# A change to a kernel

A Trainium2 kernel in Tile. Each change is traced through the code before it is run; then its result is given, and at the end why.

## The inputs

From the reference program:

~~~python
D_MODEL = 1024
BATCH = 1
SEQ = 1024
DEPTH = 2
POOL_WINDOWS = (2, 4, 8, 16)
N_POOL_GROUPS = 4
POOL_GROUP_DIM = D_MODEL // 16
POOL_WIDTH = N_POOL_GROUPS * POOL_GROUP_DIM
HEAD_DIM = 64
N_Q_HEADS = D_MODEL // 128
N_KV_HEADS = 2
GROUP = N_Q_HEADS // N_KV_HEADS
Q_WIDTH = N_Q_HEADS * HEAD_DIM
KV_WIDTH = N_KV_HEADS * HEAD_DIM
WINDOW = 128
ROT_DIM = HEAD_DIM // 4
ROPE_THETA = 500000.0
CONV_WIDTH = D_MODEL // 4
CONV_K = 3
N_BRANCHES = 3
IN_WIDTH = POOL_WIDTH + Q_WIDTH + 2 * KV_WIDTH + 3 * CONV_WIDTH + N_BRANCHES * D_MODEL
D_FF = ((8 * D_MODEL // 3 + 127) // 128) * 128
FFN_K = 3
ALPHA = (2 * DEPTH) ** 0.25
BETA = (8 * DEPTH) ** -0.25
LN_EPS = 1e-5
MASK_VALUE = -1e30
kernel_name = "hybrid_pool_swa_shortconv_deepnorm"
_drawn_inputs = setup_inputs
def setup_inputs(seed: int = 0) -> dict:
    key = jax.random.key(seed)
    ks = jax.random.split(key, 20)
    nrm = lambda k, shape, scale: jax.random.normal(k, shape, jnp.float32) * scale
    x = nrm(ks[0], (BATCH, SEQ, D_MODEL), 1.0)
    offset = jax.random.randint(ks[1], (BATCH, 1), 0, 1024, dtype=jnp.int32)
    positions = offset + jnp.arange(SEQ, dtype=jnp.int32)[None, :]
    return {
        "x": x,
        "positions": positions,
        "w_in": nrm(ks[2], (DEPTH, D_MODEL, IN_WIDTH), D_MODEL ** -0.5),
        "w_pool": nrm(ks[3], (DEPTH, N_POOL_GROUPS, POOL_GROUP_DIM, POOL_GROUP_DIM), POOL_GROUP_DIM ** -0.5),
        "pool_scale": 1.0 + nrm(ks[4], (DEPTH, POOL_WIDTH), 0.1),
        "attn_sinks": nrm(ks[5], (DEPTH, N_Q_HEADS), 0.5),
        "conv_w": nrm(ks[6], (DEPTH, CONV_K, CONV_WIDTH), CONV_K ** -0.5),
        "w_branch_a": nrm(ks[7], (DEPTH, POOL_WIDTH, D_MODEL), POOL_WIDTH ** -0.5),
        "w_branch_b": nrm(ks[8], (DEPTH, Q_WIDTH, D_MODEL), Q_WIDTH ** -0.5),
        "w_branch_c": nrm(ks[9], (DEPTH, CONV_WIDTH, D_MODEL), CONV_WIDTH ** -0.5),
        "w_o": nrm(ks[10], (DEPTH, D_MODEL, D_MODEL), BETA * D_MODEL ** -0.5),
        "ln1_g": 1.0 + nrm(ks[11], (DEPTH, D_MODEL), 0.02),
        "ln1_b": nrm(ks[12], (DEPTH, D_MODEL), 0.02),
        "w_up": nrm(ks[13], (DEPTH, D_MODEL, 2 * D_FF), D_MODEL ** -0.5),
        "ffn_conv_w": nrm(ks[14], (DEPTH, FFN_K, 2 * D_FF), FFN_K ** -0.5),
        "w_down": nrm(ks[15], (DEPTH, D_FF, D_MODEL), BETA * D_FF ** -0.5),
        "ln2_g": 1.0 + nrm(ks[16], (DEPTH, D_MODEL), 0.02),
        "ln2_b": nrm(ks[17], (DEPTH, D_MODEL), 0.02),
    }
def setup_inputs(seed=0):
    import zlib
    import numpy as np
    out = dict(_drawn_inputs(seed))
    spreads = {}
    factors = {'attn_sinks': 163.298, 'w_branch_b': 2.807}
    for name, (base, spread) in spreads.items():
        noise = np.random.default_rng([zlib.crc32(name.encode()), seed]).standard_normal(out[name].shape)
        drawn = base * np.exp(spread * noise) if base else spread * noise
        out[name] = __import__('jax').numpy.asarray(drawn.astype(out[name].dtype))
    for name, factor in factors.items():
        out[name] = (out[name] * factor).astype(out[name].dtype)
    return out
~~~

## The kernel

This version passes the check below. Parts that the changes do not touch are left out, as marked.

~~~python
import itertools
import math
from contextlib import ExitStack
import numpy as np
import concourse.bass as bass
import concourse.tile as tile
from concourse import mybir
from concourse.masks import make_identity
F32 = mybir.dt.float32
F32R = mybir.dt.float32r
I32 = mybir.dt.int32
AF = mybir.ActivationFunctionType
ALU = mybir.AluOpType
AX = mybir.AxisListType
P = 128
S = 1024
D = 1024
DEPTH = 2
HALF = 512
NKP = 4
D_FF = 2816
NFF = D_FF // P
NBLK = S // P
NJ = NFF // 2
LATE = 8
STATIONARY = ("A11", "A12", "S2", "S1", "S3", "S4", "A22")
WINDOWS = (2, 4, 8, 16)
ALPHA = (2 * DEPTH) ** 0.25
LN_EPS = 1e-5
MASK_VALUE = -1e30
SCALE = 64 ** -0.5
C_CONV, C_PSC, C_FFN = 0, 6, 8
NPAR = 8 + 3 * 2 * NFF
K_COR, K_INVW, K_LAST, K_INVF = 0, 32, 34, 36
NCST = 37
WARM = 20
MAGIC = 1.5 * 2.0 ** 23
# ... lines 38 to 46 left out
class Trunk:
    def __init__(self, ctx, tc, ins, out):
        self.tc, self.nc, self.ins, self.out = tc, tc.nc, ins, out
        pool = lambda name, bufs, **kw: ctx.enter_context(tc.tile_pool(name=name, bufs=bufs, **kw))
        self.cp = pool("consts", 1)
        self.sb = pool("sb", 1)
        self.ps = pool("ps", 1, space=bass.MemoryType.PSUM)
        self.dram = pool("dram", 1, space=bass.MemoryType.DRAM)
        self.n = 0
    BUFS = {"X": 14, "t": 6, "s": 3, "pt": 3, "q": 1, "ql": 1, "ws": 3, "w": 6}
    def name(self, tag):
        self.n += 1
        return f"{tag}_{self.n}"
    def new(self, shape, dtype, tag):
        return self.sb.tile(shape, dtype, tag=tag, name=self.name(tag), bufs=self.BUFS[tag])
    def small(self, cols, tag, bufs=4):
        return self.sb.tile([P, cols], F32, tag=tag, name=self.name(tag), bufs=bufs)
    def bank(self):
        return self.ps.tile([P, HALF], F32, tag="b", name=self.name("b"), bufs=8)
    def split(self, hi, lo, src, e_hi="scalar", e_lo="vector"):
        if e_hi == "scalar":
            self.nc.scalar.copy(hi, src)
        else:
            self.nc.vector.tensor_copy(hi, src)
        eng = self.nc.gpsimd if e_lo == "gpsimd" else self.nc.vector
        return eng.tensor_tensor(lo, src, hi.bitcast(F32), op=ALU.subtract)
    def weight(self, src, cols=1024, parts=1):
        st = self.new([P, 1024], F32, "ws")
        hi = self.new([P, 1024], F32R, "w")
        lo = self.new([P, 1024], F32R, "w")
# ... lines 77 to 80 left out
        return hi, lo
    def product(self, out, pairs, start=True, stop=True, more=False):
        n = len(pairs)
        for i, (wh, wl, xh, xl) in enumerate(pairs):
            self.nc.tensor.matmul(out, wh, xh, start=start and i == 0, stop=False, skip_group_check=more)
            self.nc.tensor.matmul(out, wh, xl, start=False, stop=False, skip_group_check=more)
            self.nc.tensor.matmul(out, wl, xh, start=False, stop=stop and i == n - 1, skip_group_check=more)
    def urgent(self):
        return self.tc.high_priority(offset=900)
    def pending(self, n=1):
        for _ in range(min(n, len(self.pend))):
            self.pend.pop(0)()
    def constants(self):
        nc, cp = self.nc, self.cp
        self.mask = self.new([P, 256], F32, "q")
        nc.gpsimd.memset(self.mask, 0.0)
        nc.gpsimd.affine_select(out=self.mask[:], in_=self.mask[:], pattern=[[1, 256]],
                                compare_op=ALU.is_gt, fill=MASK_VALUE, base=0, channel_multiplier=-1)
        nc.gpsimd.affine_select(out=self.mask[:], in_=self.mask[:], pattern=[[-1, 256]],
                                compare_op=ALU.is_ge, fill=MASK_VALUE, base=P, channel_multiplier=1)
        self.mask_r = cp.tile([P, 2, 256], F32R, name="mask_r")
        for i in range(2):
            nc.vector.tensor_copy(self.mask_r[:, i, :], self.mask[:])
        self.ident_r = cp.tile([P, P], F32R, name="ident_r")
        nc.vector.tensor_copy(self.ident_r[:], self.ident[:])
        self.cst = cp.tile([P, NCST], F32, name="cst")
        nc.scalar.dma_start(self.cst[:], self.ins["cst"])
        self.eps = cp.tile([P, 1], F32, name="eps")
        nc.vector.memset(self.eps, LN_EPS)
        self.hpi = cp.tile([P, 1], F32, name="hpi")
        nc.vector.memset(self.hpi, math.pi / 2)
    def parameters(self):
        self.par, self.sink = [], []
        for l in range(DEPTH):
            par = self.cp.tile([P, NPAR], F32, name=f"par{l}")
            self.nc.sync.dma_start(par[:], self.ins["par"][l])
            sink = self.cp.tile([P, 2, 8], F32, name=f"sink{l}")
            self.nc.sync.dma_start(sink[:, 0, :], self.ins["sinks"][l:l + 1, :].partition_broadcast(P))
            self.nc.vector.tensor_scalar(sink[:, 1, :], sink[:, 0, :], -1.0, None, op0=ALU.mult)
            self.par.append(par)
            self.sink.append(sink)
    def rope_tables(self):
        nc = self.nc
        pos = self.new([P, 64], I32, "q")
        src = self.ins["positions"].rearrange("o (c j) -> (o c) j", j=64)
        for f in range(8):
            nc.scalar.dma_start(pos[f * 16:(f + 1) * 16, :], src)
        work = self.new([P, 5, 64], F32, "ql")
        ang, turns, tab = work[:, 0, :], work[:, 1, :], work[:, 2:5, :]
        nc.vector.tensor_copy(ang, pos[:])
        nc.vector.tensor_scalar(ang, ang, self.cst[:, K_INVF:K_INVF + 1], None, op0=ALU.mult)
        nc.vector.tensor_scalar(turns, ang, 1.0 / (2 * math.pi), MAGIC, op0=ALU.mult, op1=ALU.add)
        nc.vector.tensor_scalar(turns, turns, MAGIC, None, op0=ALU.subtract)
        for c in two_pi_parts():
            nc.vector.scalar_tensor_tensor(ang, turns, -c, ang, op0=ALU.mult, op1=ALU.add)
        pi = float(np.nextafter(np.float32(math.pi), np.float32(0)))
        nc.vector.tensor_scalar(ang, ang, pi, -pi, op0=ALU.min, op1=ALU.max)
        nc.scalar.activation(tab[:, 0, :], ang, AF.Abs)
        nc.scalar.activation(tab[:, 0, :], tab[:, 0, :], AF.Sin, scale=-1.0, bias=self.hpi[:])
        nc.scalar.activation(tab[:, 1, :], ang, AF.Sin)
        nc.vector.tensor_scalar(tab[:, 2, :], tab[:, 1, :], -1.0, None, op0=ALU.mult)
        rows = self.dram.tile([3, 8, S], F32, name="rope_rows")
        for i in range(3):
            nc.scalar.dma_start(rows[i].rearrange("f (c j) -> (f c) j", j=64), tab[:, i, :])
        cos = self.new([P, S], F32, "t")
        sin = self.new([P, S], F32, "t")
        nc.vector.memset(cos, 1.0)
        nc.vector.memset(sin, 0.0)
        for base in (0, 64):
            for half in range(2):
                lo = base + 8 * half
                nc.scalar.dma_start(cos[lo:lo + 8, :], rows[0])
                nc.scalar.dma_start(sin[lo:lo + 8, :], rows[2 - half])
        self.tables = self.dram.tile([2, P, S], F32, name="rope_tables")
        nc.scalar.dma_start(self.tables[0], cos[:])
        nc.scalar.dma_start(self.tables[1], sin[:])
    def new_blocks(self, names):
        for b in names:
            self.xc[b] = [self.new([P, 4, HALF], F32R, "X") for _ in range(2)]
    def first_loads(self):
        nc = self.nc
        self.xc = {}
        self.new_blocks(("B11", "B21"))
        w0 = self.new([P, 1024], F32, "ws")
        src = self.ins["w_in"][0, 0]
        def w(c, e_lo):
            nc.sync.dma_start(w0[:, c * HALF:(c + 1) * HALF], src[:, c * HALF:(c + 1) * HALF])
            return self.made(w0[:, c * HALF:(c + 1) * HALF], e_lo)
        f = {}
# ... lines 170 to 205 left out
    def stats(self, z, halves=(0, 1), st=None):
        st = st or self.sb.tile([P, 2, 6], F32, tag="st", name=self.name("st"), bufs=4)
        for c in halves:
            self.nc.vector.bn_stats(st[:, c, :], z[:, c * HALF:(c + 1) * HALF])
        return st
    def norm(self, z, g, b, last="gpsimd", st=None, then=None):
        nc = self.nc
        st = st or self.stats(z)
        mv = self.small(2, "mv")
        nc.vector.bn_aggr(mv[:], st[:])
        sd = self.small(1, "sd")
        nc.scalar.activation(sd[:], mv[:, 1:2], AF.Sqrt, bias=self.eps[:])
        r = self.small(1, "r")
        nc.vector.reciprocal(r[:], sd[:])
        ve = self.small(1, "ve")
        nc.vector.tensor_scalar(ve[:], mv[:, 1:2], LN_EPS, None, op0=ALU.add)
        nc.vector.scalar_tensor_tensor(ve[:], ve[:], r[:], r[:], op0=ALU.mult, op1=ALU.mult)
        nc.vector.tensor_scalar(ve[:], ve[:], -0.5, 1.5, op0=ALU.mult, op1=ALU.add)
        nc.vector.tensor_tensor(r[:], r[:], ve[:], op=ALU.mult)
        if last in ("halves", "shared"):
            nc.vector.scalar_tensor_tensor(z[:], z[:], mv[:, 0:1], g[:], op0=ALU.subtract, op1=ALU.mult)
            for c in range(2):
                cs = slice(c * HALF, (c + 1) * HALF)
                if c and last == "shared":
                    nc.scalar.mul(z[:, cs], z[:, cs], r[:])
                    nc.gpsimd.tensor_tensor(z[:, cs], z[:, cs], b[:, cs], op=ALU.add)
                else:
                    nc.vector.scalar_tensor_tensor(z[:, cs], z[:, cs], r[:], b[:, cs], op0=ALU.mult, op1=ALU.add)
                if then:
                    then(cs)
            return
        nc.vector.scalar_tensor_tensor(z[:], z[:], mv[:, 0:1], g[:], op0=ALU.subtract, op1=ALU.mult)
        nc.scalar.mul(z[:], z[:], r[:])
        getattr(nc, last).tensor_tensor(z[:], z[:], b[:], op=ALU.add)
    def turn(self, name, src, i):
        ps = self.bank()
        for k in range(4):
            self.nc.tensor.transpose(ps[:, k * P:(k + 1) * P], src[:, k * P:(k + 1) * P], self.ident[:])
        hi, lo = (x[:, :, i * P:(i + 1) * P] for x in self.xc[name])
        with self.tc.high_priority(offset=300):
            self.split(hi, lo, ps[:].rearrange("p (k c) -> p k c", c=P))
    def to_first(self, y, i, spill):
        if i == 0:
            self.new_blocks(("B11", "B21"))
        self.nc.scalar.dma_start(spill, y[:])
        self.turn("B11", y[:, :HALF], i)
        self.turn("B21", y[:, HALF:], i)
    def to_second(self, x, y, i, spill):
        nc = self.nc
        if i == 0:
            self.new_blocks(("T2", "T1", "T3", "T4", "B22"))
        nc.scalar.dma_start(spill, y[:])
        v = self.new([P, 2, HALF], F32, "w")
        w = self.new([P, 2, HALF], F32, "w")
        t1, t2, t3, t4 = v[:, 0, :], v[:, 1, :], w[:, 0, :], w[:, 1, :]
        with self.tc.high_priority(offset=300):
            nc.vector.tensor_tensor(t1, y[:, :HALF], x[:, :HALF], op=ALU.subtract)
            nc.gpsimd.tensor_tensor(t3, y[:, HALF:], y[:, :HALF], op=ALU.subtract)
            nc.vector.tensor_tensor(t2, y[:, HALF:], t1, op=ALU.subtract)
            nc.vector.tensor_tensor(t4, t2, x[:, HALF:], op=ALU.subtract)
        for name, s in (("T1", t1), ("T2", t2), ("B22", y[:, HALF:]), ("T3", t3), ("T4", t4)):
            self.turn(name, s, i)
    def gains(self, l, i, tag="t"):
        g = self.new([P, D], F32, tag)
        b = self.new([P, D], F32, tag)
        self.nc.sync.dma_start(g[:], self.ins["ln"][l, i, 0:1, :].partition_broadcast(P))
        self.nc.sync.dma_start(b[:], self.ins["ln"][l, i, 1:2, :].partition_broadcast(P))
        return g, b
    def rotate(self, c, cos, sin):
        nc = self.nc
        swp = self.new([P, S], F32, "pt")
        nc.scalar.copy(swp[:], c[:])
        for base in (0, 64):
            nc.scalar.dma_start(swp[base:base + 8, :], c[base + 8:base + 16, :])
            nc.scalar.dma_start(swp[base + 8:base + 16, :], c[base:base + 8, :])
        nc.vector.tensor_tensor(c[:], c[:], cos[:], op=ALU.mult)
        nc.vector.tensor_tensor(swp[:], swp[:], sin[:], op=ALU.mult)
        nc.vector.tensor_tensor(c[:], c[:], swp[:], op=ALU.add)
        return self.parts(swp, c)
    def parts(self, hi, c):
        hi, lo = hi[:].bitcast(F32R), c[:].bitcast(F32R)
        self.split(hi, lo, c[:], "scalar", "gpsimd")
        return hi, lo
    def windows(self, u, i):
        nc, cst = self.nc, self.cst
        ping = [self.new([P, S], F32, "pt") for _ in range(2)]
        cur, steps = u, 2 + 2 * i
        for s in range(steps):
            d = 1 << s
            nxt = ping[s % 2]
            c = cst[:, K_LAST + i:K_LAST + i + 1] if s == steps - 1 else 1.0
            nc.scalar.copy(nxt[:, :d], cur[:, :d])
            nc.vector.scalar_tensor_tensor(nxt[:, d:], cur[:, :S - d], c, cur[:, d:], op0=ALU.mult, op1=ALU.add)
            cur = nxt
        nc.vector.tensor_tensor(cur[:, :16], cur[:, :16], cst[:, K_COR + 16 * i:K_COR + 16 * i + 16], op=ALU.mult)
        nc.vector.scalar_tensor_tensor(u[:], cur[:], cst[:, K_INVW + i:K_INVW + i + 1], u[:],
                                       op0=ALU.mult, op1=ALU.subtract)
    def project(self, l, tables, first):
        nc = self.nc
        st = {}
        def kv(k, v):
            st["tab"] = tables()
            hi, lo = self.rotate(k, *st["tab"])
            for n in range(2):
                own, other = slice(64 * n, 64 * n + 64), slice(64 - 64 * n, P - 64 * n)
                self.store(1, self.kd[n, own], hi[own])
                self.store(1, self.kd[n, other], lo[own])
            def keys_first():
                for c in range(2):
                    pt = self.bank()
                    for i in range(4):
                        b = 4 * c + i
                        nc.tensor.transpose(pt[:, i * P:(i + 1) * P], v[:, b * P:(b + 1) * P], self.ident[:])
                    t = self.new([P, 2, HALF], F32, "pt")
                    t = t[:].bitcast(F32R)
                    self.split(t[:, 0], t[:, 1], pt[:])
                    self.store(1, self.vd[:, :, c * HALF:(c + 1) * HALF].rearrange("a p c -> p a c"), t)
            self.todo.append((self.pairs + 1, keys_first))
        def qq(i):
            def then(*c):
                for j in range(2):
                    for n, x in enumerate(self.rotate(c[j], *st["tab"])):
                        self.store(1, self.qd[:, :, n, 2 * i + j, :].rearrange("b c q -> c b q"),
                                   x.rearrange("c (b q) -> c b q", q=P))
            return then
        def gated_conv(i):
            def then(xc, gc):
                w = lambda k: self.par[l][:, C_CONV + 3 * i + k:C_CONV + 3 * i + k + 1]
                nc.vector.tensor_tensor(xc[:], xc[:], gc[:], op=ALU.mult)
                y = st["y", i] = self.new([P, S], F32, "pt")
                nc.scalar.mul(y[:], xc[:], w(2))
                for k in (1, 0):
                    d = 2 - k
                    nc.vector.scalar_tensor_tensor(y[:, d:], xc[:, :S - d], w(k), y[:, d:], op0=ALU.mult, op1=ALU.add)
            return then
        def operand(n, hi, c):
            for i, x in enumerate(self.parts(hi, c)):
                self.store(1, self.opd[n, :, i], x)
        def gate_b(*c):
            for i in range(2):
                nc.vector.tensor_tensor(c[i][:], c[i][:], st["y", i][:], op=ALU.mult)
                operand(i, st["y", i], c[i])
        def pooled(*c):
            for i in range(2):
                self.windows(c[i], i)
                def mapped(i=i):
                    wh, wl = self.weight(self.ins["w_pool"][l, i], P)
                    hi, lo = (self.new([P, S], F32R, "pt") for _ in range(2))
                    self.split(hi[:], lo[:], c[i][:], "scalar", "gpsimd")
                    for h in range(2):
                        cs = slice(h * HALF, (h + 1) * HALF)
                        po = self.bank()
                        self.product(po[:], [(wh[:, :P], wl[:, :P], hi[:, cs], lo[:, cs])])
                        nc.scalar.mul(c[i][:, cs], po[:], self.par[l][:, C_PSC + i:C_PSC + i + 1])
                    operand(2 + i, self.new([P, S], F32, "pt"), c[i])
                self.todo.append((self.pairs + 2 + i, mapped))
        def gate(n):
            def then(*c):
                for i in range(2):
                    nc.scalar.activation(c[i][:], c[i][:], AF.Sigmoid)
                    self.store(1, self.gates[2 * n + i], c[i][:])
            return then
        gates = [gate(n) for n in range(12)]
        thens = gates[:2] + [kv, qq(0), qq(1), gates[2], gated_conv(0), gated_conv(1), gate_b, gates[3], pooled] + gates[4:]
        made, second = first or (None, None)
        if second:
            self.pend.append(lambda: None)
            self.pend.append(lambda: (second(), self.rope_tables(), self.parameters()))
        self.run_pairs([self.pair([self.ins["w_in"][l, 2 * n + i] for i in range(2)], True, then,
                                  made if n == 0 else None) for n, then in enumerate(thens)])
    def queries(self, b, n):
        q = self.new([P, 2, 4, P], F32R, "t")
        for h in range(2):
            self.nc.gpsimd.dma_start(q[64 * h:64 * h + 64], self.qd[b, 64 * n:64 * n + 64])
        return q
    def scores(self, l, b, n):
        nc = self.nc
        qs = self.qs.pop((b, n))
        nk = 256 if b else P
        k0 = (b + 1) * P - nk
        p = self.new([P, 4, 256], F32, "s")
        m = self.small(4, "m")
        pss = []
        for jj in range(2):
            ps = self.bank()
            v = ps[:].rearrange("p (a b) -> p a b", a=2)[:, :, 0:nk]
            nc.tensor.matmul(v, self.ident_r[:], self.mask_r[:, :, 256 - nk:], start=True, stop=False,
                             skip_group_check=True)
            for j in range(2):
                for part in range(2):
                    nc.tensor.matmul(v[:, j], qs[:, part, 2 * jj + j, :], self.ks[:, n, k0:k0 + nk], start=False,
                                     stop=part == 1, skip_group_check=True)
            nc.vector.tensor_reduce(m[:, 2 * jj:2 * jj + 2], v, axis=AX.X, op=ALU.max)
            pss.append(v)
        sink, turned = (self.sink[l][:, i, 4 * n:4 * n + 4] for i in range(2))
        nc.vector.scalar_tensor_tensor(m[:], m[:], -SCALE, turned, op0=ALU.mult, op1=ALU.min)
# ... lines 402 to 404 left out
        for j in range(4):
            nc.scalar.activation(p[:, j, 0:nk], pss[j // 2][:, j % 2], AF.Exp, bias=m[:, j:j + 1], scale=SCALE,
                                 accum_out=den[:, j:j + 1])
        nc.scalar.activation(es[:], es[:], AF.Exp)
# ... lines 409 to 412 left out
        return p, nk
    def flip(self, b, p, nk):
        pairs = []
        for kb in range(nk // P):
# ... lines 417 to 423 left out
        return pairs
    def attend(self, b, n, pairs):
        own, cols = slice(64 * n, 64 * n + 64), slice(b % 4 * P, b % 4 * P + P)
        po = self.bank()
        self.product(po[:], [(self.vs[:, 0, blk * P:(blk + 1) * P], self.vs[:, 1, blk * P:(blk + 1) * P],
                              t[:, 0, :], t[:, 1, :]) for blk, t in pairs])
        hi, lo = (x[own, :, cols] for x in self.ob[b // 4])
        self.split(hi, lo, po[own, :].rearrange("p (a b) -> p a b", a=4))
    def gated(self, out, sig, pairs):
        ps = self.bank()
        self.product(ps[:], pairs)
        self.nc.vector.tensor_tensor(out, sig, ps[:], op=ALU.mult)
    def merge(self, l):
# ... lines 437 to 441 left out
        def weights(name, d):
            w[name, d] = self.weight(self.ins[name][l, d])
        self.ks, self.vs = big(), big()
        nc.gpsimd.dma_start(self.ks[:], self.kd.rearrange("n p c -> p n c"))
        self.qs = {steps[0]: self.queries(*steps[0])}
        oc = [big(), big()]
        for i in range(2):
            nc.gpsimd.dma_start(oc[i][:], self.opd[i])
        weights("w_ac", 0)
        self.qs[steps[1]] = self.queries(*steps[1])
        nc.gpsimd.dma_start(self.vs[:], self.vd.rearrange("n p c -> p n c"))
        self.flush(True)
        merged = [self.new([P, 2, S], F32, "X")]
        oa = [big(), big()]
        for i in range(2):
            nc.gpsimd.dma_start(oa[i][:], self.opd[2 + i])
        self.ob = [[self.new([P, 4, HALF], F32R, "X") for _ in range(2)]]
        merged += [self.new([P, 2, S], F32, "X") for _ in range(3)]
        self.ob.append([self.new([P, 4, HALF], F32R, "X") for _ in range(2)])
        m = lambda e: merged[e // 2][:, e % 2]
        def sig(n, cs=slice(0, S)):
            t = self.new([P, S], F32, "t")
            sync.dma_start(t[:, cs], self.gates[n][:, cs])
            return t
        def unit(a, e):
# ... lines 467 to 509 left out
    def output(self, l, merged):
        nc = self.nc
        self.xc = {}
        zs = [None] * 8
        for h in range(2):
# ... lines 515 to 519 left out
            for eh in range(2):
                groups = [(0, 1), (2, 3)] if h and eh else [(0, 1, 2, 3)]
                for group in groups:
                    acc = {}
                    for kp in range(NKP):
# ... lines 525 to 531 left out
                        for t in group:
# ... lines 533 to 535 left out
                            self.product(acc[t][:], [
                                (mt[kp][:, 0, k, ts], mt[kp][:, 1, k, ts], wh[:, k * HALF:(k + 1) * HALF],
                                 wl[:, k * HALF:(k + 1) * HALF]) for k in range(2)], kp == 0, kp == NKP - 1)
                        if (kp or eh) and group[0] == 0:
                            self.pending()
                    for t in group:
                        z = zs[4 * h + t][:, eh * HALF:(eh + 1) * HALF]
                        nc.vector.scalar_tensor_tensor(z, z, ALPHA, acc[t][:], op0=ALU.mult, op1=ALU.add)
                    if eh:
                        for i in group:
                            t = 4 * h + i
                            self.norm(zs[t], g, b, "vector" if h else "gpsimd")
                            self.pend.append((lambda t=t, i=i: self.to_second(zs[i], zs[t], i, self.spill1[t])) if h else
                                             (lambda t=t, i=i: self.to_first(zs[t], i, self.spill1[t])))
    def made(self, src, e_lo="vector"):
        t = self.new([P, 2, HALF], F32R, "w")
        self.split(t[:, 0, :], t[:, 1, :], src, "scalar", e_lo)
        return t[:, 0, :], t[:, 1, :]
    def store(self, delay, dst, src):
        self.later.append((self.pairs + delay, dst, src))
    def flush(self, all=False):
        for n, dst, src in [x for x in self.later if all or x[0] <= self.pairs]:
            self.nc.sync.dma_start(dst, src if src.dtype == F32 else src.bitcast(F32))
        self.later = [] if all else [x for x in self.later if x[0] > self.pairs]
    def pair(self, srcs, parity, then, made=None):
        nc = self.nc
        st = {}
        lo, hi = slice(0, HALF), slice(HALF, 1024)
        flat = lambda x: x.rearrange("p (q c) -> p q c", c=P) if parity else x
        part = lambda x, h: (x[:].rearrange("p (q two c) -> p two q c", two=2, c=P)[:, h] if parity
                             else x[:, h * HALF:(h + 1) * HALF])
        def load(i):
            w = self.new([P, 1024], F32, "ws")
            nc.sync.dma_start(w[:], srcs[i])
            return w
        def run(ps, a, b, fresh, end):
            wh, wl = a
            xh, xl = self.xc[b]
            self.product(ps, [(wh[:, k * P:(k + 1) * P], wl[:, k * P:(k + 1) * P], xh[:, k], xl[:, k])
                              for k in range(4)], fresh, end, True)
        def begin():
# ... lines 577 to 582 left out
            st["a"] = a
            run(a[:], w11, "B11", True, False)
            u = st["u"] = self.new([P, 2, HALF], F32, "s")
            nc.scalar.copy(u[:, 0, :], a[:])
            run(b[:], w12, "B21", True, True)
            st["c"] = [self.new([P, S], F32, "t") for _ in range(2)]
            nc.vector.tensor_tensor(part(st["c"][0], 0), flat(u[:, 0, :]), flat(b[:]), op=ALU.add)
        def rest():
            a, (ca, cb), u = st["a"], st["c"], st["u"]
            a11, a12 = st["w0"][:, lo], st["w0"][:, hi]
            w1 = load(1)
            a21, a22 = w1[:, lo], w1[:, hi]
            self.flush()
            sub = lambda out, x, y: nc.gpsimd.tensor_tensor(out, x, y, op=ALU.subtract)
            s1 = self.new([P, HALF], F32, "ql")
            nc.gpsimd.tensor_tensor(s1[:], a21, a22, op=ALU.add)
            sub(a21, a11, a21)
            sub(a11, s1[:], a11)
            w2 = self.made(a11)
# ... lines 602 to 606 left out
            c, d = self.bank(), self.bank()
            run(a[:], w2, "T2", False, False)
            nc.scalar.copy(u[:, 1, :], a[:])
            run(c[:], w1, "T1", True, False)
# ... lines 611 to 622 left out
        return begin, rest
    def run_pairs(self, pairs):
        pairs[0][0]()
        self.pending()
        pairs[1][0]()
        self.pending(len(self.pend))
        pairs[0][1]()
        pairs[1][1]()
        for begin, rest in pairs[2:-2]:
            begin()
            self.due()
            rest()
        for part in (0, 1):
            for p in pairs[-2:]:
                p[part]()
                self.due()
    def due(self):
        for n, f in [x for x in self.todo if x[0] <= self.pairs]:
            f()
        self.todo = [x for x in self.todo if x[0] > self.pairs]
    def activated(self, l, f, ca, cb):
        nc, par = self.nc, self.par[l]
        t = []
        for i, c in enumerate((ca, cb)):
            j = f + i * NFF
            w = lambda k: par[:, C_FFN + 3 * j + k:C_FFN + 3 * j + k + 1]
            y = self.new([P, S], F32, "q" if i else "pt")
            nc.scalar.mul(y[:], c[:], w(2))
            for k in (1, 0):
                d = 2 - k
                nc.vector.scalar_tensor_tensor(y[:, d:], c[:, :S - d], w(k), y[:, d:], op0=ALU.mult, op1=ALU.add)
            t.append(y)
        h = t[0]
        nc.scalar.activation(h[:], h[:], AF.Silu)
        nc.vector.tensor_tensor(h[:], h[:], t[1][:], op=ALU.mult)
        if f % 2 == 0:
            self.h_even = h
            return
        view = lambda x: x[:].rearrange("p (t two c) -> p t two c", two=2, c=P)
        h0, h1 = view(self.h_even), view(h)
        a11, a21, a12, a22 = h0[:, :, 0, :], h0[:, :, 1, :], h1[:, :, 0, :], h1[:, :, 1, :]
        s = self.new([P, 2, HALF], F32, "t")
        r = self.new([P, 2, HALF], F32, "t")
        four = lambda x: x.rearrange("p (t c) -> p t c", c=P)
        s1, s3, s2, s4 = four(s[:, 0, :]), four(s[:, 1, :]), four(r[:, 0, :]), four(r[:, 1, :])
        nc.gpsimd.tensor_tensor(s1, a21, a22, op=ALU.add)
        nc.gpsimd.tensor_tensor(s3, a11, a21, op=ALU.subtract)
        nc.gpsimd.tensor_tensor(s2, s1, a11, op=ALU.subtract)
        nc.gpsimd.tensor_tensor(s4, a12, s2, op=ALU.subtract)
        blocks = zip(("A11", "A12", "A22", "S1", "S3", "S2", "S4"), (a11, a12, a22, s1, s3, s2, s4))
        for name, src in blocks:
            self.store(2, four(self.hs[STATIONARY.index(name), f // 2]), src)
    def down(self, l):
        nc = self.nc
        last = l + 1 == DEPTH
        wd = self.ins["w_down"]
        lo, hi = slice(0, HALF), slice(HALF, 1024)
        bank_a = [self.bank() for _ in range(4)]
        bank_x = [self.bank() for _ in range(4)]
        kept, t2 = [None] * NJ, [None] * NJ
        y = [None] * 8
        stages = itertools.cycle(("ws", "X", "s"))
        def operands(n, name, j, late):
            st = self.new([P, 1024], F32, next(stages))
            if late or (n == 0 and j < 4):
                both = self.new([P, 2, 1024], F32R, "X")
                wh, wl = both[:, 0, :], both[:, 1, :]
            else:
                wh, wl = self.new([P, 1024], F32R, "w")[:], self.new([P, 1024], F32R, "w")[:]
            nc.sync.dma_start(st[:, lo], self.hs[n, j])
            w0, w1 = wd[l, 2 * j], wd[l, 2 * j + 1]
            other = None
            if name == "A11":
                nc.sync.dma_start(st[:, hi], w0[:, lo])
            elif name == "A12":
                nc.sync.dma_start(st[:, hi], w1[:, lo])
            elif name == "S2":
                b1 = self.new([P, 1024], F32, next(stages))
                nc.sync.dma_start(b1[:], w0)
                nc.sync.dma_start(st[:, hi], w1[:, hi])
                if j % 2 == 0:
                    kept[j] = self.new([P, 2, 2, HALF], F32, "X")
                if j % 4 == 0:
                    t2[j] = self.new([P, 4, HALF], F32, "X")
                k, other = kept[j - j % 2][:, j % 2], t2[j - j % 4][:, j % 4]
                nc.gpsimd.tensor_tensor(k[:, 0, :], b1[:, hi], b1[:, lo], op=ALU.subtract)
                nc.gpsimd.tensor_tensor(other, st[:, hi], k[:, 0, :], op=ALU.subtract)
                nc.gpsimd.tensor_tensor(k[:, 1, :], st[:, hi], b1[:, hi], op=ALU.subtract)
            elif name in ("S1", "S3"):
                other = kept[j - j % 2][:, j % 2, int(name == "S3"), :]
            elif name == "S4":
                nc.sync.dma_start(st[:, hi], w1[:, hi])
            else:
                nc.sync.dma_start(st[:, hi], w1[:, lo])
                nc.gpsimd.tensor_tensor(st[:, hi], t2[j - j % 4][:, j % 4], st[:, hi], op=ALU.subtract)
            if other is None:
                self.split(wh, wl, st[:], "scalar", "gpsimd" if n > 4 and j % 2 else "vector")
            else:
                self.split(wh[:, lo], wl[:, lo], st[:, lo])
                self.split(wh[:, hi], wl[:, hi], other)
            return wh, wl
        def add(q, odd, cs, ps, first, op):
            z = y[2 * q + odd][:, cs]
            with self.urgent():
                if first:
                    nc.vector.scalar_tensor_tensor(z, z, ALPHA, ps, op0=ALU.mult, op1=op)
                else:
                    nc.vector.tensor_tensor(z, z, ps, op=op)
        def step(banks, q, ops, first, end):
            wh, wl = ops
            ts = slice(q * P, (q + 1) * P)
            self.product(banks[q][:], [(wh[:, ts], wl[:, ts], wh[:, hi], wl[:, hi])], first, end, True)
        plan = [
            ("A11", bank_a, True, False, [(0, lo, True, ALU.add)]),
            ("A12", bank_x, True, True, [(0, lo, False, ALU.add)]),
            ("S2", bank_a, False, False, [(0, hi, True, ALU.add)]),
            ("S1", bank_x, True, False, [(1, hi, True, ALU.add)]),
            ("S3", bank_a, False, True, [(1, hi, False, ALU.add), (1, lo, True, ALU.add)]),
            ("S4", bank_x, False, True, [(0, hi, False, ALU.add)]),
            ("A22", bank_a, True, True, [(1, lo, False, ALU.subtract)]),
        ]
        for n, (name, banks, fresh, closes, reads) in enumerate(plan):
            if n == 5:
                g, b = self.gains(l, 1)
            held = []
            for j in range(NJ):
                if n == 0 and j == 3:
                    self.flush(True)
                late = last and n == 6 and j >= NJ - LATE
                ops = operands(n, name, j, late)
                if late:
                    held.append((j, ops))
                    continue
                for q in range(4):
                    step(banks, q, ops, fresh and j == 0, closes and j == NJ - 1)
                if n == 0 and j == 6:
                    for t in range(8):
                        y[t] = self.new([P, D], F32, "pt" if t in (0, 1, 2) else "q" if t == 3 else "t")
                        nc.sync.dma_start(y[t][:], self.spill1[t])
                if n == 6 and j in (3, 5, 7, 9):
                    self.pending()
            for q in range(4):
                for j, ops in held:
                    step(banks, q, ops, False, j == NJ - 1)
                for odd, cs, first, op in reads:
                    add(q, odd, cs, banks[q][:], first, op)
                if n >= 5:
                    self.finish(l, 2 * q + n - 5, y, g, b)
    def finish(self, l, t, y, g, b):
        nc = self.nc
        z = y[t]
        if l + 1 < DEPTH:
            self.norm(z, g, b, "vector" if t == 7 else "gpsimd")
            self.pend.append(lambda: self.to_second(y[t - 1], z, t // 2, self.spill[t]) if t % 2
                             else self.to_first(z, t // 2, self.spill[t]))
        elif t == 7:
            out = lambda cs: (nc.sync if cs.start else nc.scalar).dma_start(self.out[t, :, cs], z[:, cs])
            self.norm(z, g, b, "halves", None, out)
        else:
            self.norm(z, g, b, "vector")
            nc.sync.dma_start(self.out[t], z[:])
    def feed_forward(self, l):
        self.hs = self.dram.tile([7, NJ, P, HALF], F32, name=f"h_blocks{l}")
        self.run_pairs([self.pair([self.ins["w_up"][l, 2 * f + i] for i in range(2)], False,
                                  lambda ca, cb, f=f: self.activated(l, f, ca, cb)) for f in range(NFF)])
        self.down(l)
    def load_tables(self):
        cos, sin = self.new([P, S], F32, "t"), self.new([P, S], F32, "t")
        self.nc.sync.dma_start(cos[:], self.tables[0])
        self.nc.sync.dma_start(sin[:], self.tables[1])
        return cos, sin
    def run(self):
        self.pend, self.later, self.todo, self.pairs = [], [], [], 0
        self.spill = self.dram.tile([8, P, D], F32, name="spill")
        self.spill1 = self.dram.tile([8, P, D], F32, name="spill1")
        self.kd = self.dram.tile([2, P, S], F32, name="k_parts")
        self.vd = self.dram.tile([2, P, S], F32, name="v_parts")
        self.qd = self.dram.tile([NBLK, P, 2, 4, P], F32, name="q_parts")
        self.opd = self.dram.tile([4, P, 2, S], F32, name="branch_parts")
        self.gates = self.dram.tile([24, P, S], F32, name="gates")
        with self.tc.manual_schedule(engines={mybir.EngineType.SP, mybir.EngineType.PE}):
            warm = self.small(1, "warm", 1)
            self.nc.vector.memset(warm, 0.0)
            self.nc.scalar.copy(warm[:], warm[:])
            self.ident = self.cp.tile([P, P], F32, name="ident")
            make_identity(self.nc, self.ident)
            hot = self.bank()
            for i in range(WARM):
                self.nc.tensor.transpose(hot[:, 0:P], self.ident[:], self.ident[:])
            first = self.first_loads()
            self.constants()
            for l in range(DEPTH):
                self.project(l, self.load_tables, first if l == 0 else None)
                self.merge(l)
                self.feed_forward(l)
def column_tiles(w, order=None):
    k, n = w.shape
    t = w.reshape(k // P, P, n // P, P).transpose(2, 1, 0, 3)
    if order is not None:
        t = t[order]
    return np.ascontiguousarray(t).reshape(-1, P, k)
def per_partition(v):
    t = v.reshape(-1, v.shape[-1] // P, P)
    return t.transpose(2, 1, 0).reshape(P, -1)
# ... lines 827 to 839 left out
        u, q, k, v, xc, gb, gc, gates = np.split(w, np.cumsum([256, 512, 128, 128, 256, 256, 256]), axis=1)
# ... lines 841 to 848 left out
        wac.append(np.concatenate([a, c], axis=2).reshape(4, 2, P, 512).transpose(0, 2, 1, 3).reshape(4, P, 1024))
# ... lines 850 to 875 left out
def kernel(**inputs):
# ... lines 877 to 880 left out
    aps = {n: nc.dram_tensor(f"in_{n}", a.shape, mybir.dt.from_np(a.dtype), kind="ExternalInput").ap()
           for n, a in arrays.items()}
    out = nc.dram_tensor("out_0", (8, P, D), F32, kind="ExternalOutput").ap()
# ... lines 884 to 889 left out
~~~

## The check

Each version is built for the chip and then run in the instruction-level simulator with its race detector on. The run must end, and the outputs must be finite and agree with the reference within bounds. A version can fail by a data race, a semaphore race, a deadlock, NaN or inf, wrong values, a read of memory that it has not written, or a refusal by the build. The simulator fills memory that was never written with NaN and refuses most reads of bytes that still belong to an earlier tile. Tile gives a tile its slot at its first write; tiles of one tag take their slots in the order in which the code first writes them, while other ready work may be reordered; a deadlock over slots is found when the kernel is built.

## Change 1, to the kernel above

~~~diff
--- before.py
+++ after.py
@@ -92,22 +92,21 @@
             self.pend.pop(0)()
     def constants(self):
         nc, cp = self.nc, self.cp
-        self.mask = self.new([P, 256], F32, "q")
+        self.mask = self.new([P, 256], F32, "ql")
         nc.gpsimd.memset(self.mask, 0.0)
         nc.gpsimd.affine_select(out=self.mask[:], in_=self.mask[:], pattern=[[1, 256]],
                                 compare_op=ALU.is_gt, fill=MASK_VALUE, base=0, channel_multiplier=-1)
         nc.gpsimd.affine_select(out=self.mask[:], in_=self.mask[:], pattern=[[-1, 256]],
                                 compare_op=ALU.is_ge, fill=MASK_VALUE, base=P, channel_multiplier=1)
-        self.mask_r = cp.tile([P, 2, 256], F32R, name="mask_r")
-        for i in range(2):
-            nc.vector.tensor_copy(self.mask_r[:, i, :], self.mask[:])
+        self.mask_r = cp.tile([P, 1, 256], F32R, name="mask_r")
+        nc.vector.tensor_copy(self.mask_r[:, 0, :], self.mask[:])
         self.ident_r = cp.tile([P, P], F32R, name="ident_r")
         nc.vector.tensor_copy(self.ident_r[:], self.ident[:])
         self.cst = cp.tile([P, NCST], F32, name="cst")
         nc.scalar.dma_start(self.cst[:], self.ins["cst"])
-        self.eps = cp.tile([P, 1], F32, name="eps")
+        both = cp.tile([P, 2], F32, name="biases")
+        self.eps, self.hpi = both[:, 0:1], both[:, 1:2]
         nc.vector.memset(self.eps, LN_EPS)
-        self.hpi = cp.tile([P, 1], F32, name="hpi")
         nc.vector.memset(self.hpi, math.pi / 2)
     def parameters(self):
         self.par, self.sink = [], []
@@ -121,13 +120,13 @@
             self.sink.append(sink)
     def rope_tables(self):
         nc = self.nc
-        pos = self.new([P, 64], I32, "q")
         src = self.ins["positions"].rearrange("o (c j) -> (o c) j", j=64)
+        work = self.cp.tile([P, 5, 64], F32, name="angles")
+        pos = work[:, 4, :].bitcast(I32)
         for f in range(8):
-            nc.scalar.dma_start(pos[f * 16:(f + 1) * 16, :], src)
-        work = self.new([P, 5, 64], F32, "ql")
+            nc.gpsimd.dma_start(pos[f * 16:(f + 1) * 16, :], src)
         ang, turns, tab = work[:, 0, :], work[:, 1, :], work[:, 2:5, :]
-        nc.vector.tensor_copy(ang, pos[:])
+        nc.vector.tensor_copy(ang, pos)
         nc.vector.tensor_scalar(ang, ang, self.cst[:, K_INVF:K_INVF + 1], None, op0=ALU.mult)
         nc.vector.tensor_scalar(turns, ang, 1.0 / (2 * math.pi), MAGIC, op0=ALU.mult, op1=ALU.add)
         nc.vector.tensor_scalar(turns, turns, MAGIC, None, op0=ALU.subtract)
@@ -136,12 +135,15 @@
         pi = float(np.nextafter(np.float32(math.pi), np.float32(0)))
         nc.vector.tensor_scalar(ang, ang, pi, -pi, op0=ALU.min, op1=ALU.max)
         nc.scalar.activation(tab[:, 0, :], ang, AF.Abs)
-        nc.scalar.activation(tab[:, 0, :], tab[:, 0, :], AF.Sin, scale=-1.0, bias=self.hpi[:])
+        nc.scalar.activation(tab[:, 0, :], tab[:, 0, :], AF.Sin, scale=-1.0, bias=self.hpi)
         nc.scalar.activation(tab[:, 1, :], ang, AF.Sin)
         nc.vector.tensor_scalar(tab[:, 2, :], tab[:, 1, :], -1.0, None, op0=ALU.mult)
         rows = self.dram.tile([3, 8, S], F32, name="rope_rows")
         for i in range(3):
-            nc.scalar.dma_start(rows[i].rearrange("f (c j) -> (f c) j", j=64), tab[:, i, :])
+            nc.gpsimd.dma_start(rows[i].rearrange("f (c j) -> (f c) j", j=64), tab[:, i, :])
+        self.rows = rows
+    def rope_spread(self):
+        nc, rows = self.nc, self.rows
         cos = self.new([P, S], F32, "t")
         sin = self.new([P, S], F32, "t")
         nc.vector.memset(cos, 1.0)
@@ -149,11 +151,11 @@
         for base in (0, 64):
             for half in range(2):
                 lo = base + 8 * half
-                nc.scalar.dma_start(cos[lo:lo + 8, :], rows[0])
-                nc.scalar.dma_start(sin[lo:lo + 8, :], rows[2 - half])
+                nc.sync.dma_start(cos[lo:lo + 8, :], rows[0])
+                nc.sync.dma_start(sin[lo:lo + 8, :], rows[2 - half])
         self.tables = self.dram.tile([2, P, S], F32, name="rope_tables")
-        nc.scalar.dma_start(self.tables[0], cos[:])
-        nc.scalar.dma_start(self.tables[1], sin[:])
+        nc.sync.dma_start(self.tables[0], cos[:])
+        nc.sync.dma_start(self.tables[1], sin[:])
     def new_blocks(self, names):
         for b in names:
             self.xc[b] = [self.new([P, 4, HALF], F32R, "X") for _ in range(2)]
@@ -214,7 +216,7 @@
         mv = self.small(2, "mv")
         nc.vector.bn_aggr(mv[:], st[:])
         sd = self.small(1, "sd")
-        nc.scalar.activation(sd[:], mv[:, 1:2], AF.Sqrt, bias=self.eps[:])
+        nc.scalar.activation(sd[:], mv[:, 1:2], AF.Sqrt, bias=self.eps)
         r = self.small(1, "r")
         nc.vector.reciprocal(r[:], sd[:])
         ve = self.small(1, "ve")
@@ -284,7 +286,7 @@
         return self.parts(swp, c)
     def parts(self, hi, c):
         hi, lo = hi[:].bitcast(F32R), c[:].bitcast(F32R)
-        self.split(hi, lo, c[:], "scalar", "gpsimd")
+        self.split(hi, lo, c[:], "vector", "gpsimd")
         return hi, lo
     def windows(self, u, i):
         nc, cst = self.nc, self.cst
@@ -308,8 +310,8 @@
             hi, lo = self.rotate(k, *st["tab"])
             for n in range(2):
                 own, other = slice(64 * n, 64 * n + 64), slice(64 - 64 * n, P - 64 * n)
-                self.store(1, self.kd[n, own], hi[own])
-                self.store(1, self.kd[n, other], lo[own])
+                self.store(self.kd[n, own], hi[own])
+                self.store(self.kd[n, other], lo[own])
             def keys_first():
                 for c in range(2):
                     pt = self.bank()
@@ -319,13 +321,13 @@
                     t = self.new([P, 2, HALF], F32, "pt")
                     t = t[:].bitcast(F32R)
                     self.split(t[:, 0], t[:, 1], pt[:])
-                    self.store(1, self.vd[:, :, c * HALF:(c + 1) * HALF].rearrange("a p c -> p a c"), t)
+                    self.store(self.vd[:, :, c * HALF:(c + 1) * HALF].rearrange("a p c -> p a c"), t)
             self.todo.append((self.pairs + 1, keys_first))
         def qq(i):
             def then(*c):
                 for j in range(2):
                     for n, x in enumerate(self.rotate(c[j], *st["tab"])):
-                        self.store(1, self.qd[:, :, n, 2 * i + j, :].rearrange("b c q -> c b q"),
+                        self.store(self.qd[:, :, n, 2 * i + j, :].rearrange("b c q -> c b q"),
                                    x.rearrange("c (b q) -> c b q", q=P))
             return then
         def gated_conv(i):
@@ -340,7 +342,7 @@
             return then
         def operand(n, hi, c):
             for i, x in enumerate(self.parts(hi, c)):
-                self.store(1, self.opd[n, :, i], x)
+                self.store(self.opd[n, :, i], x)
         def gate_b(*c):
             for i in range(2):
                 nc.vector.tensor_tensor(c[i][:], c[i][:], st["y", i][:], op=ALU.mult)
@@ -363,14 +365,15 @@
             def then(*c):
                 for i in range(2):
                     nc.scalar.activation(c[i][:], c[i][:], AF.Sigmoid)
-                    self.store(1, self.gates[2 * n + i], c[i][:])
+                    nc.scalar.dma_start(self.gates[2 * n + i], c[i][:])
             return then
         gates = [gate(n) for n in range(12)]
         thens = gates[:2] + [kv, qq(0), qq(1), gates[2], gated_conv(0), gated_conv(1), gate_b, gates[3], pooled] + gates[4:]
         made, second = first or (None, None)
         if second:
             self.pend.append(lambda: None)
-            self.pend.append(lambda: (second(), self.rope_tables(), self.parameters()))
+            self.pend.append(lambda: (second(), self.parameters()))
+            self.todo.append((1, self.rope_spread))
         self.run_pairs([self.pair([self.ins["w_in"][l, 2 * n + i] for i in range(2)], True, then,
                                   made if n == 0 else None) for n, then in enumerate(thens)])
     def queries(self, b, n):
@@ -389,7 +392,7 @@
         for jj in range(2):
             ps = self.bank()
             v = ps[:].rearrange("p (a b) -> p a b", a=2)[:, :, 0:nk]
-            nc.tensor.matmul(v, self.ident_r[:], self.mask_r[:, :, 256 - nk:], start=True, stop=False,
+            nc.tensor.matmul(v, self.ident_r[:], self.mask_r[:, :, 256 - nk:].to_broadcast([P, 2, nk]), start=True, stop=False,
                              skip_group_check=True)
             for j in range(2):
                 for part in range(2):
@@ -450,7 +453,6 @@
         weights("w_ac", 0)
         self.qs[steps[1]] = self.queries(*steps[1])
         nc.gpsimd.dma_start(self.vs[:], self.vd.rearrange("n p c -> p n c"))
-        self.flush(True)
         merged = [self.new([P, 2, S], F32, "X")]
         oa = [big(), big()]
         for i in range(2):
@@ -544,19 +546,16 @@
                     if eh:
                         for i in group:
                             t = 4 * h + i
-                            self.norm(zs[t], g, b, "vector" if h else "gpsimd")
+                            with self.urgent():
+                                self.norm(zs[t], g, b, "vector" if h else "gpsimd")
                             self.pend.append((lambda t=t, i=i: self.to_second(zs[i], zs[t], i, self.spill1[t])) if h else
                                              (lambda t=t, i=i: self.to_first(zs[t], i, self.spill1[t])))
     def made(self, src, e_lo="vector"):
         t = self.new([P, 2, HALF], F32R, "w")
         self.split(t[:, 0, :], t[:, 1, :], src, "scalar", e_lo)
         return t[:, 0, :], t[:, 1, :]
-    def store(self, delay, dst, src):
-        self.later.append((self.pairs + delay, dst, src))
-    def flush(self, all=False):
-        for n, dst, src in [x for x in self.later if all or x[0] <= self.pairs]:
-            self.nc.sync.dma_start(dst, src if src.dtype == F32 else src.bitcast(F32))
-        self.later = [] if all else [x for x in self.later if x[0] > self.pairs]
+    def store(self, dst, src):
+        self.nc.gpsimd.dma_start(dst, src if src.dtype == F32 else src.bitcast(F32))
     def pair(self, srcs, parity, then, made=None):
         nc = self.nc
         st = {}
@@ -592,7 +591,6 @@
             a11, a12 = st["w0"][:, lo], st["w0"][:, hi]
             w1 = load(1)
             a21, a22 = w1[:, lo], w1[:, hi]
-            self.flush()
             sub = lambda out, x, y: nc.gpsimd.tensor_tensor(out, x, y, op=ALU.subtract)
             s1 = self.new([P, HALF], F32, "ql")
             nc.gpsimd.tensor_tensor(s1[:], a21, a22, op=ALU.add)
@@ -671,7 +669,7 @@
         nc.gpsimd.tensor_tensor(s4, a12, s2, op=ALU.subtract)
         blocks = zip(("A11", "A12", "A22", "S1", "S3", "S2", "S4"), (a11, a12, a22, s1, s3, s2, s4))
         for name, src in blocks:
-            self.store(2, four(self.hs[STATIONARY.index(name), f // 2]), src)
+            self.store(four(self.hs[STATIONARY.index(name), f // 2]), src)
     def down(self, l):
         nc = self.nc
         last = l + 1 == DEPTH
@@ -746,9 +744,7 @@
                 g, b = self.gains(l, 1)
             held = []
             for j in range(NJ):
-                if n == 0 and j == 3:
-                    self.flush(True)
-                late = last and n == 6 and j >= NJ - LATE
+                late = n == 6 and j >= NJ - (LATE if last else 6)
                 ops = operands(n, name, j, late)
                 if late:
                     held.append((j, ops))
@@ -759,11 +755,13 @@
                     for t in range(8):
                         y[t] = self.new([P, D], F32, "pt" if t in (0, 1, 2) else "q" if t == 3 else "t")
                         nc.sync.dma_start(y[t][:], self.spill1[t])
-                if n == 6 and j in (3, 5, 7, 9):
+                if n == 6 and j in (3, 4):
                     self.pending()
             for q in range(4):
                 for j, ops in held:
                     step(banks, q, ops, False, j == NJ - 1)
+                if held and q < 2:
+                    self.pending()
                 for odd, cs, first, op in reads:
                     add(q, odd, cs, banks[q][:], first, op)
                 if n >= 5:
@@ -772,7 +770,8 @@
         nc = self.nc
         z = y[t]
         if l + 1 < DEPTH:
-            self.norm(z, g, b, "vector" if t == 7 else "gpsimd")
+            with self.urgent():
+                self.norm(z, g, b, "vector" if t == 7 else "gpsimd")
             self.pend.append(lambda: self.to_second(y[t - 1], z, t // 2, self.spill[t]) if t % 2
                              else self.to_first(z, t // 2, self.spill[t]))
         elif t == 7:
@@ -787,12 +786,12 @@
                                   lambda ca, cb, f=f: self.activated(l, f, ca, cb)) for f in range(NFF)])
         self.down(l)
     def load_tables(self):
-        cos, sin = self.new([P, S], F32, "t"), self.new([P, S], F32, "t")
+        cos, sin = self.new([P, S], F32, "q"), self.new([P, S], F32, "pt")
         self.nc.sync.dma_start(cos[:], self.tables[0])
         self.nc.sync.dma_start(sin[:], self.tables[1])
         return cos, sin
     def run(self):
-        self.pend, self.later, self.todo, self.pairs = [], [], [], 0
+        self.pend, self.todo, self.pairs = [], [], 0
         self.spill = self.dram.tile([8, P, D], F32, name="spill")
         self.spill1 = self.dram.tile([8, P, D], F32, name="spill1")
         self.kd = self.dram.tile([2, P, S], F32, name="k_parts")
@@ -811,6 +810,7 @@
                 self.nc.tensor.transpose(hot[:, 0:P], self.ident[:], self.ident[:])
             first = self.first_loads()
             self.constants()
+            self.rope_tables()
             for l in range(DEPTH):
                 self.project(l, self.load_tables, first if l == 0 else None)
                 self.merge(l)
~~~

### Trace

1. The diff, hunk by hunk.
- `constants`: the mask moves from tag "q" to "ql"; `mask_r` shrinks to [P,1,256]; `eps` and `hpi` become columns of one [P,2] tile.
- `rope_tables`: `work` moves to the consts pool, `pos` becomes an int32 view of `work[:, 4, :]`, and its DMAs move to gpsimd. The cos/sin part becomes `rope_spread`, on sync.
- `norm`: `self.eps` without `[:]`. `parts`: the high half goes to vector.
- `store`/`flush`: the delayed sync stores become immediate gpsimd DMAs, gates go to scalar DMAs, and both flush calls in `merge` and `down` and the one in `rest` go away.
- `project`: `rope_spread` enters `todo` with key 1.
- `scores`: the mask operand is broadcast.
- `output`, `finish`: norms run under `urgent()`.
- `down`: layer 0 holds six A22 operands; pops move to j = 3, 4 and q = 0, 1.
- `load_tables`: cos in "q", sin in "pt". `run`: `rope_tables` follows `constants`.

2. Mask. The three gpsimd writes are followed by one vector copy into `mask_r[:, 0, :]`, and the "ql" slot (one buffer) is then free for `s1`. The matmul reads `mask_r[:, :, 256 - nk:].to_broadcast([P, 2, nk])`. With nk = 256 it is [P,2,256], with nk = 128 it is [P,2,128] from column 128. Both match `v`, with at most 512 columns in one bank. Only a later dim has step 0; dim 0 still steps one row, as an operand needs. The values equal the two former copies.

3. `pos` aliases `tab[:, 2, :]`, since `tab` is `work[:, 2:5, :]`. Is the position data overwritten too early? `tensor_copy(ang, pos)` is the only read of `pos`. `tab[:, 2, :]` is written last, from `tab[:, 1, :]`, which depends on `ang`. The data chain itself puts that read before the write. All eight DMAs fill 16 partitions each, 128 in all, int32 to int32, so no cast. `self.cst` and `hpi` are written in `constants`, which now runs first. The gpsimd DMAs to `rows` are F32 to F32.

4. Does `self.tables` exist before `load_tables`? `run_pairs` does begin 0, pending, begin 1, pending, rest 0, rest 1, begin 2, `due()`, rest 2. The third `then` is `kv`, which calls `tables()` at the end of pair 2's work. The increment of `self.pairs` is in left-out lines; two pairs have passed by the first `due()`, so key 1 should be met. `rope_spread` then assigns `self.tables` and writes both planes before `kv`. It is queued only for layer 0; the DRAM tile stays for layer 1.

5. Slots of "t" (6) at that point. Printed writes give c[0] of pairs 0, 1 and 2; c[1] of pairs 0 and 1 come in the rests. By the printed writes cos is the sixth and sin the seventh, so sin needs an earlier tile released, likely pair 0's c[0]. That release follows a sigmoid and a scalar DMA from rest 0, all earlier work and none of it behind the SP transfer of sin. The SP queue waits, but on nothing later than itself.

6. `load_tables` now holds one of three "pt" slots and the only "q" slot from `kv` to `qq(1)`. Two "pt" slots remain. In order: swp of k, t0 and t1 of `keys_first`, then four swp tiles. Each is released by its own gpsimd stores, which need no later tile. `gated_conv` takes y0 after sin and the last swp need no more than their own work; y0 and y1 then stay until `gate_b` with one slot spare. `mapped` takes hi, lo and one more: three, after y0 and y1 were stored. No printed code takes "q" between `kv` and `qq(1)`.

7. Layer 1: cos needs `y[3]`'s "q" slot, sin needs one of `y[0..2]`. Their last readers are in `pend`, emptied by `self.pending(len(self.pend))` before rest 0, well before `kv`. PE and SP program order agree with that.

8. Stores. Removing the delay moves each DMA earlier in program order, directly behind its source's writers. Readers (`queries`, ks, vs, oc, oa and `sig` in `merge`, `self.hs[n, j]` in `down`) all come later in code than the stores printed. Could a gpsimd read of `kd` pass a gpsimd write of it on the same queue? The Trainium skill's DMA page says same-queue DMAs are unordered and only the completion semaphore orders them; Tile tracks DRAM tiles and emits that wait. The waits that went with `flush` were no more than DMA dependences of the same kind. Sources typed F32R are still bitcast to F32, so source and destination agree.

9. `parts`: vector writes hi, gpsimd writes `lo`, which aliases `c`, elementwise as `c - hi`. The vector read of `c` comes before gpsimd overwrites it because gpsimd needs hi. In `rotate`, `swp` was last read by the vector add, on the same engine with tracked dependences.

10. `down`, layer 0, n = 6. `pend` holds to_first for t = 0, 2, 4, 6 from n = 5. j = 3 pops t = 0 and creates four "X" tiles; j = 4 pops t = 2. Operands for j = 5..10 are held in six "X" tiles. At q = 0, t = 4 pops, then finish(1) appends; at q = 1, t = 6 pops. Remaining for layer 1: t = 1, 3, 5, 7, so B11 and B21 are complete before begin 0.

11. "X" count (14). At j = 5: t2[4], t2[8], four B, one held, one staging. At j = 10: t2[8], four B, six held, perhaps one staging: 12. `kept` ended at n = 4. After the held steps all but B are free, so the ten T/B22 tiles fit: 14. For layer 1 `LATE` keeps 8 held, and `pend` is empty because `finish` appends nothing.

12. PSUM at n = 6: `bank_a` holds four; `bank_x` was read by S4's add at n = 5 and is free, so the transposes have four slots. Step sums: j = 0 uses start, j = 10 from `held` uses stop; transposes land in other banks and clear no accumulation bits of `bank_a`.

13. Space. Tagged pools: X 114688, t 24576, s 12288, pt 12288, q 4096, ql 2048, ws 12288, w 24576, in all 206848 bytes of about 212992. Consts before: mask_r 2048, two identities 1024, cst 160, eps and hpi 64, par 1152, sink 128, which is 4576. Printed smalls with den and es are about 1184. That leaves roughly 384 bytes. The change adds 1280 and removes 1024 + 32, a net growth of 224, leaving about 160. Unseen smalls in `scores` or elsewhere could take 128 bytes per tag, so the total cannot be formed exactly; it fits on the printed lines.

14. `urgent()` around norm changes priority only. The dependences on z, g, b and the small tags stay; each norm's small tiles (4 deep) are released by that norm's own ops. `self.eps` and `self.hpi` are [P,1] views written by memsets before use.

15. Weighing: no printed line yields a race, a missing write or a slot cycle. The riskiest new access is sin in "pt" across `kv` to `qq(1)`; the two remaining slots, each freed by immediate stores, close it. The main doubt is the narrow SBUF margin, which would be a build refusal, then a slot cycle in left-out code. The forecast is a pass.

Verdict before the run: it passes the check (chance of passing: 78 in 100).

### Result

The version passed the check. It also gave the right result on a Trainium2 chip.

## Why change 1 passed

A near version read memory that it had not written, or went out of bounds:

~~~text
RuntimeError: Attempt to read data for sbuf tensor X_1633_10224 (id: 1299) accessed memory that's potentially conflicting with
  - X_1470_9222 (line 61, 
~~~

From that version to this one:

~~~diff
--- before.py
+++ after.py
@@ -756,9 +756,11 @@
                         y[t] = self.new([P, D], F32, "pt" if t in (0, 1, 2) else "q" if t == 3 else "t")
                         nc.sync.dma_start(y[t][:], self.spill1[t])
-                if n == 6 and j in (3, 5, 7, 9):
+                if n == 6 and j in (3, 4):
                     self.pending()
             for q in range(4):
                 for j, ops in held:
                     step(banks, q, ops, False, j == NJ - 1)
+                if held and q < 2:
+                    self.pending()
                 for odd, cs, first, op in reads:
                     add(q, odd, cs, banks[q][:], first, op)
~~~

The riskiest place is the layer 0 tail of `down`. With `late = n == 6 and j >= NJ - (LATE if last else 6)`, j = 5 to 10 are held and leave the loop body by `continue`, so no pop placed at those j can run. `self.pend` then holds `to_first` for t = 0, 2, 4, 6. This version pops t = 0 and 2 at `j in (3, 4)`, and t = 4 and 6 at `if held and q < 2`. All four column blocks of B11 and B21 are therefore written before layer 1 calls `pairs[0][0]()`, which reads "B11" and "B21" before its first `self.pending()`.

The near version kept `j in (3, 5, 7, 9)` and had no pop in the q loop, so only j = 3 popped. Blocks 1 to 3 of those X tiles stayed unwritten when `begin` multiplied all of `xh[:, k]`. Its message reports a read of tile X_1633 in bytes tied to the older X_1470. The cut message does not name the reading instruction; it is likely that matmul. The rule comes from the code (`continue` skips the pop, and the pending list is first in, first out) and from the checker's rule on bytes of an earlier tile.

The trace in hindsight. The forecast was right. Step 10 decided it: its pops, t = 0 and 2 in the j loop and t = 4 and 6 in the q loop, recount correctly, as do the 14 X tiles of step 11 and the byte sums of step 13. Step 10 did not say that `continue` makes the old pops at j = 5, 7, 9 unreachable. Step 4 rested on the left-out increment of `self.pairs`; steps 6, 11 and 13 partly on left-out allocations in `pair`, `merge` and `scores`. The pass settles the doubts over space and over a slot cycle found by the build. The separate chip result was also right.

To carry over. When a change sends more loop trips through an early `continue`, list the deferred calls placed after it, and check that enough still run before the first reader of the tiles they fill.
